# Experts stage: a Pool-to-VectorE handshake around the early token gathers

A Trainium2 kernel in raw Bass, reviewed for correctness before it was run.

## The reference

~~~python
import math
import jax
import jax.numpy as jnp
from jax import lax
import numpy as np
D_MODEL = 1024
BATCH = 1
SEQ = 1024
DEPTH = 2
N_MIXERS = 2
N_SWA_LAYERS = (DEPTH + 1) // 2
N_DIFF_LAYERS = DEPTH // 2
HEAD_DIM = 64
QBLK = 128
SWA_HEADS = D_MODEL // HEAD_DIM
SWA_KV_HEADS = SWA_HEADS // 4
SWA_GROUP = SWA_HEADS // SWA_KV_HEADS
WINDOW = 128
KBLK = QBLK + 2 * WINDOW
SWA_QKV_WIDTH = (SWA_HEADS + 2 * SWA_KV_HEADS) * HEAD_DIM
DIFF_HEADS = D_MODEL // (2 * HEAD_DIM)
DIFF_VDIM = 2 * HEAD_DIM
DIFF_QKV_WIDTH = 2 * DIFF_HEADS * HEAD_DIM * 2 + DIFF_HEADS * DIFF_VDIM
N_GROUPS = 4
EXPERTS_PER_GROUP = 8
N_EXPERTS = N_GROUPS * EXPERTS_PER_GROUP
TOP_K = 2
D_EXPERT = D_MODEL // 2
MOE_BLK = 128
NORM_EPS = 1e-6
SUBLN_EPS = 1e-5
kernel_name = "hybrid_swa_diffattn_hmoe_encoder"
def rmsnorm(x, g, eps=NORM_EPS):
    xf = x.astype(jnp.float32)
    y = xf * lax.rsqrt(jnp.mean(xf * xf, axis=-1, keepdims=True) + eps)
    return y.astype(x.dtype) * g
def alibi_slopes(n_heads):
    h = jnp.arange(1, n_heads + 1, dtype=jnp.float32)
    return jnp.exp2(-8.0 * h / n_heads)
def lambda_init_fn(layer_idx):
    return 0.8 - 0.6 * math.exp(-0.3 * layer_idx)
def windowed_gqa_attention(h, w_qkv, w_o, sink):
    b, s, _ = h.shape
    nb = s // QBLK
    qkv = h @ w_qkv
    q = qkv[..., :SWA_HEADS * HEAD_DIM]
    k = qkv[..., SWA_HEADS * HEAD_DIM:(SWA_HEADS + SWA_KV_HEADS) * HEAD_DIM]
    v = qkv[..., (SWA_HEADS + SWA_KV_HEADS) * HEAD_DIM:]
    q = q.reshape(b, s, SWA_KV_HEADS, SWA_GROUP, HEAD_DIM) * (HEAD_DIM ** -0.5)
    k = k.reshape(b, s, SWA_KV_HEADS, HEAD_DIM)
    v = v.reshape(b, s, SWA_KV_HEADS, HEAD_DIM)
    pad = ((0, 0), (WINDOW, WINDOW), (0, 0), (0, 0))
    kp = jnp.pad(k, pad)
    vp = jnp.pad(v, pad)
    qb = q.reshape(b, nb, QBLK, SWA_KV_HEADS, SWA_GROUP, HEAD_DIM).transpose(1, 0, 2, 3, 4, 5)
    slopes = alibi_slopes(SWA_HEADS).reshape(SWA_KV_HEADS, SWA_GROUP)[:, :, None, None]
    sink_l = sink.astype(jnp.float32).reshape(SWA_KV_HEADS, SWA_GROUP)[:, :, None, None]
    def block(args):
        qi, i = args
        start = i * QBLK
        kb = lax.dynamic_slice_in_dim(kp, start, KBLK, axis=1)
        vb = lax.dynamic_slice_in_dim(vp, start, KBLK, axis=1)
        qpos = start + jnp.arange(QBLK)
        kpos = start - WINDOW + jnp.arange(KBLK)
        dist = jnp.abs(qpos[:, None] - kpos[None, :])
        valid = (kpos[None, :] >= 0) & (kpos[None, :] < s) & (dist <= WINDOW)
        logits = jnp.einsum('bqkgd,bskd->bkgqs', qi, kb).astype(jnp.float32)
        logits = logits - slopes * dist.astype(jnp.float32)
        logits = jnp.where(valid, logits, -jnp.inf)
        m = jnp.maximum(jnp.max(logits, axis=-1, keepdims=True), sink_l)
        p = jnp.exp(logits - m)
        denom = jnp.sum(p, axis=-1, keepdims=True) + jnp.exp(sink_l - m)
        probs = (p / denom).astype(vb.dtype)
        return jnp.einsum('bkgqs,bskd->bqkgd', probs, vb)
    out = lax.map(block, (qb, jnp.arange(nb)))
    out = out.transpose(1, 0, 2, 3, 4, 5).reshape(b, s, SWA_HEADS * HEAD_DIM)
    return out @ w_o
def differential_attention(h, w_qkv, w_o, lam, subln_g, lambda_init):
    b, s, _ = h.shape
    nb = s // QBLK
    qk_w = 2 * DIFF_HEADS * HEAD_DIM
    qkv = h @ w_qkv
    q = qkv[..., :qk_w].reshape(b, s, DIFF_HEADS, 2, HEAD_DIM) * (HEAD_DIM ** -0.5)
    k = qkv[..., qk_w:2 * qk_w].reshape(b, s, DIFF_HEADS, 2, HEAD_DIM)
    v = qkv[..., 2 * qk_w:].reshape(b, s, DIFF_HEADS, DIFF_VDIM)
    lamf = lam.astype(jnp.float32)
    lam_full = (jnp.exp(jnp.sum(lamf[0] * lamf[1])) - jnp.exp(jnp.sum(lamf[2] * lamf[3]))
                + lambda_init)
    slopes = alibi_slopes(DIFF_HEADS)[None, :, None, None, None]
    kpos = jnp.arange(s)
    qb = q.reshape(b, nb, QBLK, DIFF_HEADS, 2, HEAD_DIM).transpose(1, 0, 2, 3, 4, 5)
    def block(args):
        qi, i = args
        qpos = i * QBLK + jnp.arange(QBLK)
        dist = jnp.abs(qpos[:, None] - kpos[None, :]).astype(jnp.float32)
        logits = jnp.einsum('bqhcd,bshcd->bhcqs', qi, k).astype(jnp.float32) - slopes * dist
        a = jax.nn.softmax(logits, axis=-1)
        wmap = a[:, :, 0] - lam_full * a[:, :, 1]
        return jnp.einsum('bhqs,bshe->bqhe', wmap.astype(v.dtype), v)
    o = lax.map(block, (qb, jnp.arange(nb)))
    o = o.transpose(1, 0, 2, 3, 4).reshape(b, s, DIFF_HEADS, DIFF_VDIM)
    o = rmsnorm(o, subln_g, eps=SUBLN_EPS) * (1.0 - lambda_init)
    return o.reshape(b, s, DIFF_HEADS * DIFF_VDIM) @ w_o
def hierarchical_moe(h, w_group, b_group, w_router, b_router, w_gate, w_up, w_down):
    b, s, d = h.shape
    x2 = h.reshape(b * s, d)
    n = x2.shape[0]
    lg = (x2 @ w_group + b_group).astype(jnp.float32)
    pg_all = jax.nn.softmax(lg, axis=-1)
    g = jnp.argmax(lg, axis=-1)
    pg = jnp.take_along_axis(pg_all, g[:, None], axis=1)[:, 0]
    le = (x2 @ w_router + b_router).astype(jnp.float32).reshape(n, N_GROUPS, EXPERTS_PER_GROUP)
    le = jnp.take_along_axis(le, g[:, None, None], axis=1)[:, 0]
    pe = jax.nn.softmax(le, axis=-1)
    top_p, top_i = lax.top_k(pe, TOP_K)
    top_p = top_p / jnp.sum(top_p, axis=-1, keepdims=True)
    weights = pg[:, None] * top_p
    eid = g[:, None] * EXPERTS_PER_GROUP + top_i
    flat_e = eid.reshape(-1)
    flat_w = weights.reshape(-1)
    flat_t = jnp.arange(n * TOP_K) // TOP_K
    order = jnp.argsort(flat_e)
    se, st, sw = flat_e[order], flat_t[order], flat_w[order]
    counts = jnp.zeros((N_EXPERTS,), jnp.int32).at[flat_e].add(1)
    padded = ((counts + MOE_BLK - 1) // MOE_BLK) * MOE_BLK
    start = jnp.cumsum(counts) - counts
    pend = jnp.cumsum(padded)
    pstart = pend - padded
    dest = pstart[se] + (jnp.arange(n * TOP_K) - start[se])
    cap = n * TOP_K + N_EXPERTS * MOE_BLK
    n_blocks = cap // MOE_BLK
    slot_tok = jnp.zeros((cap,), jnp.int32).at[dest].set(st)
    slot_w = jnp.zeros((cap,), x2.dtype).at[dest].set(sw.astype(x2.dtype))
    block_e = jnp.minimum(jnp.searchsorted(pend, jnp.arange(n_blocks) * MOE_BLK, side='right'),
                          N_EXPERTS - 1)
    xs = x2[slot_tok].reshape(n_blocks, MOE_BLK, d)
    def expert_block(args):
        xb, e = args
        hid = jax.nn.silu(xb @ w_gate[e]) * (xb @ w_up[e])
        return hid @ w_down[e]
    ys = lax.map(expert_block, (xs, block_e)).reshape(cap, d)
    out = jnp.zeros_like(x2).at[slot_tok].add(ys * slot_w[:, None])
    return out.reshape(b, s, d)
def setup_inputs(seed: int = 0) -> dict:
    key = jax.random.key(seed)
    ks = jax.random.split(key, 20)
    f32 = jnp.float32
    nrm = lambda k, shape, scale: jax.random.normal(k, shape, f32) * scale
    return {
        "x": jax.random.normal(ks[0], (BATCH, SEQ, D_MODEL), f32),
        "norm_mix": 1.0 + nrm(ks[1], (DEPTH, D_MODEL), 0.02),
        "norm_ffn": 1.0 + nrm(ks[2], (DEPTH, D_MODEL), 0.02),
        "swa_w_qkv": nrm(ks[3], (N_SWA_LAYERS, D_MODEL, SWA_QKV_WIDTH), D_MODEL ** -0.5),
        "swa_w_o": nrm(ks[4], (N_SWA_LAYERS, SWA_HEADS * HEAD_DIM, D_MODEL), (SWA_HEADS * HEAD_DIM) ** -0.5),
        "swa_sink": nrm(ks[5], (N_SWA_LAYERS, SWA_HEADS), 0.5),
        "diff_w_qkv": nrm(ks[6], (N_DIFF_LAYERS, D_MODEL, DIFF_QKV_WIDTH), D_MODEL ** -0.5),
        "diff_w_o": nrm(ks[7], (N_DIFF_LAYERS, DIFF_HEADS * DIFF_VDIM, D_MODEL), (DIFF_HEADS * DIFF_VDIM) ** -0.5),
        "diff_lambda": nrm(ks[8], (N_DIFF_LAYERS, 4, HEAD_DIM), 0.1),
        "diff_subln": 1.0 + nrm(ks[9], (N_DIFF_LAYERS, DIFF_VDIM), 0.02),
        "moe_w_group": nrm(ks[10], (DEPTH, D_MODEL, N_GROUPS), D_MODEL ** -0.5),
        "moe_b_group": nrm(ks[11], (DEPTH, N_GROUPS), 0.01),
        "moe_w_router": nrm(ks[12], (DEPTH, D_MODEL, N_EXPERTS), D_MODEL ** -0.5),
        "moe_b_router": nrm(ks[13], (DEPTH, N_EXPERTS), 0.01),
        "moe_w_gate": nrm(ks[14], (DEPTH, N_EXPERTS, D_MODEL, D_EXPERT), D_MODEL ** -0.5),
        "moe_w_up": nrm(ks[15], (DEPTH, N_EXPERTS, D_MODEL, D_EXPERT), D_MODEL ** -0.5),
        "moe_w_down": nrm(ks[16], (DEPTH, N_EXPERTS, D_EXPERT, D_MODEL), D_EXPERT ** -0.5),
        "final_norm": 1.0 + nrm(ks[17], (D_MODEL,), 0.02),
    }
def reference(x, norm_mix, norm_ffn, swa_w_qkv, swa_w_o, swa_sink, diff_w_qkv, diff_w_o,
              diff_lambda, diff_subln, moe_w_group, moe_b_group, moe_w_router, moe_b_router,
              moe_w_gate, moe_w_up, moe_w_down, final_norm):
    for i in range(DEPTH):
        hn = rmsnorm(x, norm_mix[i])
        j = i // N_MIXERS
        if i % N_MIXERS == 0:
            x = x + windowed_gqa_attention(hn, swa_w_qkv[j], swa_w_o[j], swa_sink[j])
        else:
            x = x + differential_attention(hn, diff_w_qkv[j], diff_w_o[j], diff_lambda[j],
                                           diff_subln[j], lambda_init_fn(i))
        x = x + hierarchical_moe(rmsnorm(x, norm_ffn[i]), moe_w_group[i], moe_b_group[i],
                                 moe_w_router[i], moe_b_router[i], moe_w_gate[i],
                                 moe_w_up[i], moe_w_down[i])
    return rmsnorm(x, final_norm)
_drawn_inputs = setup_inputs
def setup_inputs(seed=0):
    import zlib
    import numpy as np
    out = dict(_drawn_inputs(seed))
    spreads = {}
    factors = {}
    for name, (base, spread) in spreads.items():
        noise = np.random.default_rng([zlib.crc32(name.encode()), seed]).standard_normal(out[name].shape)
        drawn = base * np.exp(spread * noise) if base else spread * noise
        out[name] = jnp.asarray(drawn.astype(out[name].dtype))
    for name, factor in factors.items():
        out[name] = (out[name] * factor).astype(out[name].dtype)
    return out
~~~

## The kernel before

This version passed the check below.

Parts that the change does not touch are left out, as marked.

~~~python
import math
from contextlib import ExitStack
import concourse.bass as bass
from concourse import mybir
F32 = mybir.dt.float32
F32R = mybir.dt.float32r
I32 = mybir.dt.int32
ALU = mybir.AluOpType
ACT = mybir.ActivationFunctionType
AX = mybir.AxisListType.X
P = 128
T = 1024
D = 1024
NT = T // P
KD = D // P
HALF = 512
HEAD = 64
Q_SCALE = HEAD ** -0.5
NORM_EPS = 1e-6
SUBLN_EPS = 1e-5
MASKED = -1e30
HALVES = (slice(0, 64), slice(64, 128))
GROUPS = 4
PER_GROUP = 8
EXPERTS = GROUPS * PER_GROUP
HIDDEN = 512
KH = HIDDEN // P
TOP_K = 2
CAP = 96
SPARE = T * TOP_K // CAP
ROWS = EXPERTS + SPARE
COLS = ROWS + 2
EXTRA = 24
STEPS = T // CAP
PIECE = KD * HIDDEN // 2
EARLY = 4
# ... lines 37 to 43 left out
def wait_count(eng, sem, count):
    if not (isinstance(count, int) and count == 0):
        eng.wait_ge(sem, count)
def wait_apart(eng, sem, count, passed):
    eng.wait_ge(sem, count)
    eng.sem_inc(passed, 1)
class Trunk:
    def __init__(self, nc, stack):
        self.nc, self.stack, self.used = nc, stack, []
    def sem(self, name):
        handle = self.nc.alloc_semaphore(name=name)
        self.used.append(handle)
        return handle
    def lasting_sem(self, name):
        return self.nc.alloc_semaphore(name=name)
    def clear_semaphores(self):
        numbers = sorted(h.num for h in self.used)
        spans = []
        for n in numbers:
            if spans and spans[-1][1] == n:
                spans[-1][1] = n + 1
            else:
# ... lines 66 to 71 left out
        for h in self.used:
            self.nc.release_semaphore(h)
        self.used = []
def setup(t):
    nc = t.nc
    keep = t.stack.enter_context
    t.x = keep(nc.sbuf_tensor("x_res", [P, NT, D], F32))
    t.ident = keep(nc.sbuf_tensor("ident", [P, P], F32))
    t.zero_col = keep(nc.sbuf_tensor("zero_col", [P, 1], F32))
    t.eps_col = keep(nc.sbuf_tensor("eps_col", [P, 1], F32))
    t.weight = keep(nc.sbuf_tensor("choice_weight", [P, 2, NT], F32))
# ... lines 83 to 85 left out
    t.out_slot = keep(nc.sbuf_tensor("choice_slot", [P, 2 * NT], I32))
    t.shared = keep(nc.sbuf_tensor("shared", [P, 3 * 4 * 3 * P], F32))
# ... lines 88 to 100 left out
class Router:
    def __init__(self, t, keep):
        sb = lambda what, *shape: keep(t.nc.sbuf_tensor(f"router_{what}", [P, *shape], F32))
# ... lines 104 to 114 left out
class Gain:
    def __init__(self, t, keep):
        self.b, self.loaded = keep(t.nc.sbuf_tensor("gain_b", [P, D], F32)), t.lasting_sem("gain_loaded")
# ... lines 118 to 166 left out
class Norm:
# ... lines 168 to 206 left out
    def scalar(self, act, meanwhile=()):
        for tt in range(NT + 2):
# ... lines 209 to 219 left out
            if tt >= 2:
                done = tt - 2
                act.wait_ge(self.turned, done + 1)
                if self.tiles_T and done >= self.tiles_T:
                    act.wait_ge(self.used, done - self.tiles_T + 1)
                act.copy(self.tile_T(done) if self.tiles_T else self.hi[:, :, done * P:(done + 1) * P],
                         self.turned_tile(done)).then_inc(self.copied, 1)
    def vector(self, dve, meanwhile=(), second=None):
# ... lines 228 to 230 left out
        for tt in range(NT):
# ... lines 232 to 247 left out
            else:
                dve.scalar_tensor_tensor(
# ... lines 250 to 252 left out
                   .then_inc(self.hn_ready, 1)
            if not self.tiles_T and tt >= 2:
                self.low_part(dve, tt - 2)
            if 0 < tt - NT // 2 <= len(meanwhile):
# ... lines 257 to 273 left out
class Projections:
    COLS = 3 * P
# ... lines 276 to 282 left out
    def load(self, sp, step):
        raw = self.first_raw if isinstance(step, int) and step == 0 else self.raw
        at = 0
        for column, n in self.columns(step):
# ... lines 287 to 293 left out
    def high_part(self, act, step, j):
        first = isinstance(step, int) and step == 0
        if j == 0:
            act.wait_ge(self.loaded, 48 * step + 48)
# ... lines 298 to 301 left out
    def low_part(self, dve, step, j):
        first = isinstance(step, int) and step == 0
        dve.wait_ge(self.hi_done, 3 * step + j + 1)
        raw, cols = self.first_raw if first else self.raw, slice(j * P, (j + 1) * P)
        dve.tensor_tensor(self.lo[:, :, cols], raw[:, :, cols], self.hi[:, :, cols].bitcast(F32), ALU.subtract)\
           .then_inc(self.lo_done, 1)
    def tensor(self, pe, out, step, o, first, ks=range(KD)):
        j, n = self.order[o]
        if first and o == 0:
            for tt in range(NT - 2):
                self.norm.turn(pe, tt)
        if first and o == 1:
            self.norm.turn(pe, NT - 2)
            self.norm.turn(pe, NT - 1)
        if first and (o == 0 or (n == 1 and self.order[o - 1][1] == 0 and o < 4)):
            pe.wait_ge(self.norm.banks_read, (n + 1) * NT // 2)
        if n == 0 and 0 in ks:
            pe.wait_ge(self.lo_done, 3 * step + j + 1)
        cols, rows = slice(j * P, (j + 1) * P), slice(n * HALF, (n + 1) * HALF)
# ... lines 321 to 325 left out
class OutProjection:
# ... lines 327 to 356 left out
    def tensor(self, pe, tt):
        pe.wait_ge(self.o_lo_done, 2 * tt + 2)
        for k in range(KD):
# ... lines 360 to 362 left out
            for n in range(2):
                if k == 0 and tt >= 2:
                    pe.wait_ge(self.added, 2 * (tt - 2) + n + 1)
                cols = slice(n * HALF, (n + 1) * HALF)
# ... lines 367 to 377 left out
def windowed_attention(t, gain, w_qkv, w_o, sink, x_rows, args):
    nc = t.nc
    KV = 4
    QH = 4
    NQ = KV * QH
    WIN = 3 * P
# ... lines 384 to 386 left out
    TILES = sum(tiles)
    with ExitStack() as ctx:
        sb = lambda *a: ctx.enter_context(nc.sbuf_tensor(*a))
        S = ctx.enter_context(nc.psum_tensor("a0_S", [P, 4, HALF], F32))
        TO = ctx.enter_context(nc.psum_tensor("a0_TO", [P, 4, HALF], F32))
        TB, O = TO[:, 0:2, :], TO[:, 2:4, :]
# ... lines 393 to 427 left out
        with nc.Block() as block:
# ... lines 429 to 451 left out
            def _(act):
                norm.scalar(act, [lambda j=j: projections.high_part(act, 0, j) for j in range(3)])
                def group(g, last_group):
# ... lines 455 to 468 left out
                    for o in range(6):
# ... lines 470 to 478 left out
                        else:
                            for there in HALVES:
                                act.copy(k_hi[there, cols], out[0:64])
                            act.copy(kvT[:, cols], out).then_inc(hi_ready, 1)
                        if n == 1 and j < 2 and not last_group:
                            projections.high_part(act, g + 1, j)
                        if o in (3, 4):
                            exponentials(o - 3)
                    for i in range(NT):
# ... lines 488 to 494 left out
                        if i >= 1:
                            turned_out(i)
                        if i == 3 and not last_group:
                            projections.high_part(act, g + 1, 2)
                with act.Fori(0, KV - 1) as g:
# ... lines 500 to 509 left out
            def _(dve):
# ... lines 511 to 522 left out
                OWN = 4 + 5 * NT
# ... lines 524 to 531 left out
                def group(g, last_group):
# ... lines 533 to 596 left out
                    for i in range(2, NT):
# ... lines 598 to 600 left out
                        heads_out(i - 1)
                        if i in (2, 4) and not last_group:
                            projections.low_part(dve, g + 1, i // 2)
                    if last_group:
# ... lines 605 to 619 left out
            def _(pe):
                AHEAD, REST = {6: range(0, 2), 7: range(2, 3)}, range(3, KD)
                def group(g, first_group, last_group):
# ... lines 623 to 642 left out
                    def product(i):
# ... lines 644 to 660 left out
                        turn(1)
                        if i in AHEAD and not last_group:
                            projections.tensor(pe, projected(0), g + 1, 0, False, AHEAD[i])
                        if i >= 2:
# ... lines 665 to 670 left out
                    for o in range(6):
                        (j, n), out = projections.order[o], projected(o)
                        if o == 0 and not first_group:
                            projections.tensor(pe, out, g, o, False, REST)
                            continue
# ... lines 676 to 701 left out
def route(t, name, layer, moe):
    nc = t.nc
    NL = GROUPS + EXPERTS
    PAD = EXPERTS // 2
    PARTS = ((0, NT // 2), (NT // 2, NT))
    with ExitStack() as ctx:
        sb = lambda *a: ctx.enter_context(nc.sbuf_tensor(*a))
        ps = lambda *a: ctx.enter_context(nc.psum_tensor(*a))
# ... lines 710 to 744 left out
        diff, ex = v("diff", NT), moe.second_part
        pick = v("pick", 2, NT * EXPERTS)
        place, extra0, more = moe.place, v("extra0", 2 * NT), v("more", 2 * NT)
        over = v("over", EXPERTS * STEPS)
# ... lines 749 to 764 left out
        with nc.Block(no_gpsimd_drain=True) as block:
# ... lines 766 to 874 left out
            def _(dve):
# ... lines 876 to 948 left out
                own(ts_(expert[:, :], code[:, :, :].rearrange("p a b -> p (a b)"), -1.0, 64.0, ALU.mult, ALU.add))
                by_expert = pick[:, :, :].rearrange("p c (a b) -> p (c a) b", b=EXPERTS)
                over_slots = lambda a, n: a.unsqueeze(2).broadcast_to((P, 2 * NT, n))
                own(tt_(token_hot[:, :, :], hot[:, :, :].rearrange("p c (a b) -> p (c a) b", b=EXPERTS),
                        over_slots(token[:, :], EXPERTS), ALU.mult))
                dve.wait_ge(counted, 2)
                own(tt_(pick[:, :, :], hot[:, :, :], C_ps[:, 0:NT * EXPERTS].unsqueeze(1).broadcast_to((P, 2, NT * EXPERTS)), ALU.mult))
                own(red(place[:, :], by_expert, AX, ALU.add))
                def place_hots(c):
# ... lines 958 to 1003 left out
def differential_attention(t, w_qkv, w_o, lambda_init, x_rows, args):
    nc = t.nc
    HEADS = 8
    VD = 2 * HEAD
    QK = HEADS * 2 * HEAD
    SPAN = 2 * T - P
    with ExitStack() as ctx:
        sb = lambda *a: ctx.enter_context(nc.sbuf_tensor(*a))
        S = ctx.enter_context(nc.psum_tensor("a1_S", [P, 4, HALF], F32))
        TO = ctx.enter_context(nc.psum_tensor("a1_TO", [P, 4, HALF], F32))
        TB, O = TO[:, 0:2, :], TO[:, 2:4, :]
# ... lines 1015 to 1050 left out
        with nc.Block() as block:
# ... lines 1052 to 1071 left out
            def _(act):
# ... lines 1073 to 1078 left out
                def head(h, last_head):
# ... lines 1080 to 1093 left out
                    for o in range(6):
# ... lines 1095 to 1106 left out
                        else:
                            act.copy(vT[:, cols], out).then_inc(vT_ready, 1)
                            act.wait_ge(v_turned, 2 * h + n + 1)
                            act.copy(v_rows[:, 4 * n:4 * n + 4, :], TB[:, n, :].rearrange("p (a b) -> p a b", b=VD))\
                               .then_inc(v_rows_ready, 1)
                        if n == 1 and j < 2 and not last_head:
                            projections.high_part(act, h + 1, j)
                        if o == 4:
                            exponentials(0)
                    for i in range(NT):
# ... lines 1117 to 1123 left out
                        for b in range(2):
                            act.wait_ge(m_turned, 2 * n + b + 1)
                            act.copy(mixT[:, i % 2, b * HALF:(b + 1) * HALF], TB[:, b, :]).then_inc(mixT_ready, 1)
                        if i == 3 and not last_head:
                            projections.high_part(act, h + 1, 2)
                        if i >= 3:
# ... lines 1130 to 1145 left out
            def _(dve):
# ... lines 1147 to 1163 left out
                OWN = 2 * NT + 1
                def head(h, last_head):
# ... lines 1166 to 1195 left out
                    for o in range(6):
# ... lines 1197 to 1209 left out
                        if j < 2:
                            last.then_inc(parts_ready, 1)
                        if n == 1 and j < 2 and not last_head:
                            projections.low_part(dve, h + 1, j)
                        if o == 4:
                            biased_scores(0)
                            mix(0)
                    for i in range(NT):
# ... lines 1218 to 1221 left out
                        if i > 0:
                            mix(i)
                        if i == 4 and not last_head:
                            projections.low_part(dve, h + 1, 2)
                    head_out(NT - 2)
# ... lines 1227 to 1255 left out
            def _(pe):
                REST = range(4, KD)
                def head(h, first_head, last_head):
# ... lines 1259 to 1304 left out
                    for o in range(6):
                        (j, n), out = projections.order[o], projected(o)
                        if o == 4:
                            pe.wait_ge(parts_ready, 4 * h + 1)
                        projections.tensor(pe, out, h, o, first_head, REST if o == 0 and not first_head else range(KD))
                        if o == 4:
                            pe.wait_ge(parts_ready, 4 * h + 4)
# ... lines 1312 to 1336 left out
def final_norm(t, out):
    nc = t.nc
    BUFS = 8
    with ExitStack() as ctx:
        sb = lambda *a: ctx.enter_context(nc.sbuf_tensor(*a))
# ... lines 1342 to 1382 left out
class Experts:
    def __init__(self, t, name, w_gate, w_up, w_down, dram, ctx):
        nc = t.nc
        sb = lambda *a: ctx.enter_context(nc.sbuf_tensor(*a))
        self.t, self.name = t, name
        self.weights = (w_gate, w_up, w_down)
        self.hn_rows, self.out_rows = dram
        self.raw = [sb(f"{name}_raw_gate", [P, KD * HIDDEN], F32), t.shared[:, 0:KD * HIDDEN],
                    sb(f"{name}_raw_down", [P, KD * HIDDEN], F32)]
        self.table = sb(f"{name}_table", [CAP, EXPERTS + EXTRA], I32)
        self.control = sb(f"{name}_control", [1, COLS + 1], I32)
        self.xg = sb(f"{name}_xg", [CAP, D], F32)
        s = lambda what: t.sem(f"{name}_{what}")
        self.gathered = t.lasting_sem(f"{name}_gathered")
        names = ("gate", "up", "down")
        self.raw_loaded = [[s(f"{w}_loaded_{piece}") for piece in range(2)] for w in names]
        self.hi_done, self.lo_done = ([s(f"{w}_{n}") for w in names] for n in ("hi_done", "lo_done"))
        self.hi, self.lo = ([sb(f"{name}_{n}_{w}", [P, KD * HIDDEN], F32R) for w in names[:2]] for n in ("hi", "lo"))
        in_lo = lambda a, n: self.lo[1][:, a:a + 2 * NT * n].rearrange("p (c n) -> p c n", n=n)
        self.place_hot, self.token_hot = in_lo(0, CAP), in_lo(2 * NT * CAP, EXPERTS)
        self.place, self.row, self.token, self.slot_of_row = (
            sb(f"{name}_{what}", [P, 2 * NT], F32) for what in ("place", "row", "token", "slot_of_row"))
        self.count_up = sb(f"{name}_count_up", [P, CAP], F32)
        self.spare_ps = ctx.enter_context(nc.psum_tensor(f"{name}_spare", [P, HALF], F32))
        self.group_parts = sb(f"{name}_group_parts", [P, NT, GROUPS], F32)
        self.group_share, self.second_part, self.first_share = (
            sb(f"{name}_{what}", [P, NT], F32) for what in ("group_share", "second_part", "first_share"))
    def load(self, sp, w, piece, expert, to=None):
        to = w if to is None else to
        k = KH if w == 2 else KD
        cut = slice(piece * PIECE, (piece + 1) * PIECE)
        rows = self.weights[w][expert].rearrange("(p k) n -> p (k n)", k=k) if isinstance(expert, int) else \
            self.weights[w][bass.ds(expert, 1)].rearrange("e (p k) n -> p (e k n)", k=k)
        sp.dma_start(self.raw[to][:, cut], rows[:, cut]).then_inc(self.raw_loaded[to][piece], 16)
    def high_part(self, act, w, piece):
        cut = slice(piece * PIECE, (piece + 1) * PIECE)
        act.copy(self.hi[w][:, cut], self.raw[w][:, cut]).then_inc(self.hi_done[w], 1)
    def low_part(self, eng, w, b, piece):
        eng.wait_ge(self.hi_done[w], 2 * b + piece + 1)
        cut = slice(piece * PIECE, (piece + 1) * PIECE)
        eng.tensor_tensor(self.lo[w][:, cut], self.raw[w][:, cut], self.hi[w][:, cut].bitcast(F32), ALU.subtract)\
           .then_inc(self.lo_done[w], 1)
    def gather(self, pool, rows):
        pool.indirect_dma_start(out=self.xg[:, :], out_offset=None, in_=self.hn_rows,
                                in_offset=bass.IndirectOffsetOnAxis(rows, 0)).then_inc(self.gathered, 16)
    def run(self, load_next):
        t, nc, name = self.t, self.t.nc, self.name
        with ExitStack() as ctx:
            sb = lambda *a: ctx.enter_context(nc.sbuf_tensor(*a))
            ps = lambda *a: ctx.enter_context(nc.psum_tensor(*a))
            self.hi.append(sb(f"{name}_hi_down", [P, KH * D], F32R))
            self.lo.append(sb(f"{name}_lo_down", [P, KH * D], F32R))
            hi, lo, lo_done = self.hi, self.lo, self.lo_done
            in_down = lambda a, n: lo[2][:, a:a + 2 * NT * n].rearrange("p (c n) -> p c n", n=n)
            extra_place_hot, extra_token_hot = in_down(0, CAP), in_down(2 * NT * CAP, EXTRA)
            extra_row_hot = in_down(2 * NT * (CAP + EXTRA), EXTRA)
            pick, xg, gathered = sb(f"{name}_pick", [CAP, 1], I32), self.xg, self.gathered
            x_hi, x_lo = sb(f"{name}_x_hi", [P, KD * CAP], F32R), sb(f"{name}_x_lo", [P, KD * CAP], F32R)
            gated = sb(f"{name}_gated", [CAP, HIDDEN], F32)
            hid = sb(f"{name}_hid", [CAP, HIDDEN], F32)
            h_hi, h_lo = sb(f"{name}_h_hi", [P, KH * CAP], F32R), sb(f"{name}_h_lo", [P, KH * CAP], F32R)
            y = sb(f"{name}_y", [CAP, D], F32)
            G, U, HT = ps(f"{name}_G", [P, HALF], F32), ps(f"{name}_U", [P, HALF], F32), ps(f"{name}_HT", [P, HALF], F32)
            Y, XT = ps(f"{name}_Y", [P, 2, HALF], F32), ps(f"{name}_XT", [P, 2, HALF], F32)
            s = lambda what: t.sem(f"{name}_{what}")
            gate_done, up_done, down_done = s("gate_done"), s("up_done"), s("down_done")
            picked, x_turned, x_hi_done, x_lo_done = s("picked"), s("x_turned"), s("x_hi"), s("x_lo")
            gated_done, hid_done, h_turned, h_hi_done, h_lo_done = s("gated"), s("hid"), s("h_turned"), s("h_hi"), s("h_lo")
            pick_seen = s("pick_seen")
            extra_hot, extra_listed, extra_tabled, extra_ready, weighed = s("extra_hot"), s("extra_listed"), s("extra_tabled"), s("extra_ready"), s("weighed")
            extra_ps = self.spare_ps[0:CAP, 0:EXTRA]
            y_copied, y_stored = s("y_copied"), t.lasting_sem(f"{name}_y_stored")
            def steady_blocks(eng):
                return eng.value_load(self.control[0:1, 0:1], min_val=EXPERTS - 3, max_val=ROWS - 3)
            def in_turn(eng, step):
                last = steady_blocks(eng) + 2
                step(0, True, False)
                step(1, False, False)
                with eng.Fori(2, last) as b:
                    step(b, False, False)
                step(last, False, True)
                return last
            with nc.Block(no_gpsimd_drain=True) as block:
                @block.sync
                def _(sp):
                    def load(w, piece, b, expert):
                        sp.wait_ge(lo_done[w], 2 * b + piece - 1)
                        self.load(sp, w, piece, expert)
                    def expert_of(b):
                        return sp.value_load(self.control[0:1, bass.ds(b + 1, 1)], min_val=0, max_val=EXPERTS - 1)
                    last = steady_blocks(sp) + 2
                    for w in range(2):
                        for piece in range(2):
                            load(w, piece, 1, 1)
                    second = expert_of(2)
                    for w in range(2):
                        for piece in range(2):
                            load(w, piece, 2, second)
                    for piece in range(2):
                        load(2, piece, 1, 1)
                    with sp.Fori(2, last) as b:
                        following, expert = expert_of(b + 1), expert_of(b)
                        for w in range(2):
                            for piece in range(2):
                                load(w, piece, b + 1, following)
                        for piece in range(2):
                            load(2, piece, b, expert)
                    expert = expert_of(last)
                    for piece in range(2):
                        sp.wait_ge(lo_done[0], 2 * last + 1 + piece)
                        self.load(sp, 2, piece, expert, 0)
                    load_next(sp)
                @block.gpsimd
                def _(pool):
                    def gather_first(b):
                        pool.wait_ge(x_turned, 2 * b)
                        self.gather(pool, self.table[:, b:b + 1])
                    def gather(b):
                        pool.wait_ge(gathered, 16 * b)
                        pool.tensor_copy(pick[:, :], self.table[:, b:b + 1] if isinstance(b, int) else self.table[:, bass.ds(b, 1)])\
                            .then_inc(picked, 1)
                        pool.wait_ge(x_turned, 2 * b)
                        wait_apart(pool, picked, b - 3, pick_seen)
                        self.gather(pool, pick[:, :])
                    def store(b):
                        pool.wait_ge(y_copied, b + 1)
                        rows = self.out_rows.rearrange("(r c) n -> r c n", c=CAP)
                        pool.dma_start(rows[b] if isinstance(b, int) else rows[bass.ds(b, 1)].rearrange("r c n -> (r c) n"),
                                       y[:, :]).then_inc(y_stored, 16)
                    last = steady_blocks(pool) + 2
                    for b in range(1, 4):
                        gather_first(b)
                    store(0)
                    pool.wait_ge(extra_ready, 1)
                    with pool.Fori(2, last - 1) as b:
                        gather(b + 2)
                        store(b - 1)
                    for b in (last - 2, last - 1, last):
                        store(b)
                    wait_apart(pool, y_stored, 16 * (last + 1), pick_seen)
                    for m in range(EARLY):
                        gather_back(t, pool, m, t.first_back[m], t.first_gathered[m])
                def times(pe, out, left, right, K, N, piece):
                    (l_hi, l_lo), (r_hi, r_lo) = left, right
                    for k in range(piece * K // 2, (piece + 1) * K // 2):
                        rows = slice(k * CAP, (k + 1) * CAP)
                        for n in range(N // HALF):
                            cols = slice(k * N + n * HALF, k * N + (n + 1) * HALF)
                            pe.matmul(out[n], l_hi[:, rows], r_hi[:, cols], start=(k == 0), stop=False)
                            pe.matmul(out[n], l_lo[:, rows], r_hi[:, cols], start=False, stop=False)
                            last = pe.matmul(out[n], l_hi[:, rows], r_lo[:, cols], start=False, stop=(k == K - 1))
                    return last
                @block.tensor
                def _(pe):
                    def turn_x(b):
                        pe.wait_ge(gathered, 16 * (b + 1))
                        wait_count(pe, x_lo_done, 2 * b)
                        for half in range(2):
                            for k in range(4):
                                kk = 4 * half + k
                                last = pe.transpose(XT[:, half, k * CAP:(k + 1) * CAP], xg[:, kk * P:(kk + 1) * P],
                                                    t.ident[0:CAP, 0:CAP])
                            last.then_inc(x_turned, 1)
                    def turn_h(b):
                        pe.wait_ge(hid_done, b + 1)
                        wait_count(pe, h_lo_done, b)
                        for k in range(KH):
                            last = pe.transpose(HT[:, k * CAP:(k + 1) * CAP], hid[:, k * P:(k + 1) * P],
                                                t.ident[0:CAP, 0:CAP])
                        last.then_inc(h_turned, 1)
                    def down(b, last=False):
                        w = 0 if last else 2
                        pe.wait_ge(h_lo_done, b + 1)
                        wait_count(pe, y_copied, b)
                        for piece in range(2):
                            pe.wait_ge(lo_done[w], 2 * b + piece + (3 if last else 1))
                            times(pe, (Y[0:CAP, 0, :], Y[0:CAP, 1, :]), (h_hi, h_lo), (hi[w], lo[w]), KH, D, piece)\
                                .then_inc(down_done, 1)
                    def step(b, first, last):
                        if not first:
                            pe.wait_ge(gated_done, b)
                        for piece in range(2):
                            pe.wait_ge(x_lo_done, 2 * b + piece + 1)
                            pe.wait_ge(lo_done[0], 2 * b + piece + 1)
                            times(pe, (G[0:CAP, :],), (x_hi, x_lo), (hi[0], lo[0]), KD, HIDDEN, piece).then_inc(gate_done, 1)
                        if not first:
                            turn_h(b - 1)
                            pe.wait_ge(hid_done, b)
                        for piece in range(2):
                            pe.wait_ge(lo_done[1], 2 * b + piece + 1)
                            times(pe, (U[0:CAP, :],), (x_hi, x_lo), (hi[1], lo[1]), KD, HIDDEN, piece).then_inc(up_done, 1)
                        if not last:
                            turn_x(b + 1)
                        if first:
                            extra_table()
                        else:
# ... lines 1579 to 1613 left out
                        if not first:
                            h_part(b - 1)
                            split(0, b + 1, 0)
                        split(0, b + 1, 1)
                        if not last:
                            split(1, b + 1, 0)
                            x_part(b + 1)
                            split(1, b + 1, 1)
                        if not (first or last):
                            split(2, b, 0)
                        if not first:
                            y_part(b - 1)
                        if not (first or last):
                            split(2, b, 1)
                    x_part(0)
                    split(2, 0, 0, True)
                    split(2, 0, 1, True)
                    last = in_turn(act, step)
                    h_part(last)
                    y_part(last)
                @block.vector
                def _(dve):
                    def x_part(b):
                        for half in range(2):
                            dve.wait_ge(x_hi_done, 2 * b + half + 1)
                            cut = slice(half * 4 * CAP, (half + 1) * 4 * CAP)
                            dve.tensor_tensor(x_lo[:, cut], XT[:, half, 0:4 * CAP], x_hi[:, cut].bitcast(F32), ALU.subtract)\
                               .then_inc(x_lo_done, 1)
                    def h_part(b):
                        dve.wait_ge(h_hi_done, b + 1)
                        dve.tensor_tensor(h_lo[:, :], HT[:, 0:KH * CAP], h_hi[:, :].bitcast(F32), ALU.subtract)\
                           .then_inc(h_lo_done, 1)
                    def gate_times_up(b):
                        dve.wait_ge(gated_done, b + 1)
                        dve.wait_ge(up_done, 2 * b + 2)
                        dve.tensor_tensor(hid[:, :].rearrange("q (k p) -> q p k", k=KH), gated[:, :]
                                          .rearrange("q (p k) -> q p k", k=KH), U[0:CAP, :]
                                          .rearrange("q (p k) -> q p k", k=KH), ALU.mult).then_inc(hid_done, 1)
                    def first_step():
                        for piece in range(2):
                            self.low_part(dve, 0, 1, piece)
                        x_part(1)
                        gate_times_up(0)
                        for piece in range(2):
                            self.low_part(dve, 1, 1, piece)
                        dve.wait_ge(extra_tabled, 1)
                        dve.tensor_copy(self.table[:, EXPERTS:], extra_ps).then_inc(extra_ready, 1)
                        for piece in range(2):
                            self.low_part(dve, 2, 0, piece)
                    def choice_weights():
                        own = Step(dve, weighed)
                        own(dve.tensor_reduce(self.group_share[:, :], self.group_parts[:, :, :], AX, ALU.add))
                        own(dve.reciprocal(self.group_share[:, :], self.group_share[:, :]))
                        own(dve.tensor_scalar(self.first_share[:, :], self.second_part[:, :], 1.0, None, ALU.add))
                        own(dve.reciprocal(self.first_share[:, :], self.first_share[:, :]))
                        own(dve.tensor_tensor(t.weight[:, 0, :], self.group_share[:, :], self.first_share[:, :], ALU.mult))
                        dve.tensor_tensor(t.weight[:, 1, :], t.weight[:, 0, :], self.second_part[:, :], ALU.mult)
                    def step(b, first, last):
                        if first:
                            first_step()
                            return
                        h_part(b - 1)
                        self.low_part(dve, 0, b + 1, 0)
                        self.low_part(dve, 0, b + 1, 1)
                        if not last:
                            self.low_part(dve, 1, b + 1, 0)
                            x_part(b + 1)
                            self.low_part(dve, 1, b + 1, 1)
                        gate_times_up(b)
                        if not last:
                            self.low_part(dve, 2, b, 0)
                            self.low_part(dve, 2, b, 1)
                        if isinstance(b, int) and b == 1:
                            choice_weights()
                    def extra_hots():
                        own = Step(dve, extra_listed)
                        over_slots = lambda a, n: a.unsqueeze(2).broadcast_to((P, 2 * NT, n))
                        own(dve.tensor_tensor(extra_row_hot, over_slots(self.row[:, :], EXTRA),
                                              self.count_up[:, EXPERTS:EXPERTS + EXTRA].unsqueeze(1).broadcast_to((P, 2 * NT, EXTRA)),
                                              ALU.is_equal))
                        own(dve.tensor_tensor(extra_token_hot, extra_row_hot.bitcast(F32), over_slots(self.token[:, :], EXTRA), ALU.mult))
                        own(dve.scalar_tensor_tensor(out=self.slot_of_row[:, :], in0=self.row[:, :], scalar=float(CAP),
                                                     in1=self.place[:, :], op0=ALU.mult, op1=ALU.add))
                        dve.tensor_copy(t.out_slot[:, :], self.slot_of_row[:, :])
                        dve.tensor_tensor(extra_place_hot, self.place[:, :].unsqueeze(2).broadcast_to((P, 2 * NT, CAP)),
                                          self.count_up[:, :].unsqueeze(1).broadcast_to((P, 2 * NT, CAP)), ALU.is_equal)\
                           .then_inc(extra_hot, 1)
                    x_part(0)
                    self.low_part(dve, 0, 0, 1)
                    for piece in range(2):
                        self.low_part(dve, 1, 0, piece)
                    extra_hots()
                    last = in_turn(dve, step)
                    h_part(last)
def mixture(t, name, args, layer, load_next):
    with ExitStack() as ctx:
        moe = Experts(t, name, args["moe_w_gate"][layer], args["moe_w_up"][layer], args["moe_w_down"][layer],
                      t.dram, ctx)
        route(t, f"{name}r", layer, moe)
        moe.run(load_next)
def program(nc, args, out, stages=99):
    with ExitStack() as stack:
        t = Trunk(nc, stack)
        dram = lambda n, shape, dt: nc.dram_tensor(n, shape, dt, kind="Internal").ap()
        t.dram = (dram("hn_rows", (T, D), F32), dram("out_rows", (ROWS * CAP, D), F32))
        setup(t)
        if stages >= 1:
            windowed_attention(t, args["norm_mix"][0:1, :], args["swa_w_qkv"][0], args["swa_w_o"][0],
                               args["swa_sink"][0:1, :], args["x"][0], args)
        if stages >= 2:
            def for_attention(sp):
                t.gain.load(sp, args["norm_mix"][1:2, :])
                load_lambda(t, sp, args["diff_lambda"][0], args["diff_subln"][0])
            mixture(t, "m0", args, 0, for_attention)
            t.clear_semaphores()
        if stages >= 3:
            differential_attention(t, args["diff_w_qkv"][0], args["diff_w_o"][0], 0.8 - 0.6 * math.exp(-0.3), dram("x_rows", (T, D), F32), args)
        if stages >= 4:
            mixture(t, "m1", args, 1, lambda sp: t.gain.load(sp, args["final_norm"].unsqueeze(0)))
        if stages >= 5:
            return final_norm(t, out)
        stored = t.sem("out_stored")
        with nc.Block() as block:
            @block.sync
            def _(sp):
                for tt in range(NT):
                    sp.dma_start(out[0, tt * P:(tt + 1) * P, :], t.x[:, tt, :]).then_inc(stored, 16)
                sp.wait_ge(stored, 16 * NT)
_INS = ("x", "norm_mix", "norm_ffn", "swa_w_qkv", "swa_w_o", "swa_sink", "diff_w_qkv", "diff_w_o", "diff_lambda",
        "diff_subln", "moe_w_group", "moe_b_group", "moe_w_router", "moe_b_router", "moe_w_gate", "moe_w_up",
        "moe_w_down", "final_norm")
def kernel(**inputs):
# ... lines 1746 to 1750 left out
    for name in _INS:
        a = np.ascontiguousarray(inputs[name])
        arrays[f"in_{name}_dram"] = a
        args[name] = nc.dram_tensor(f"in_{name}_dram", a.shape, mybir.dt.from_np(a.dtype), kind="ExternalInput").ap()
    out = nc.dram_tensor("out_0_dram", (1, T, D), F32, kind="ExternalOutput").ap()
# ... lines 1756 to 1759 left out
~~~

## The change

The change makes VectorE hold back part of its second expert step until GpSimd has issued the gather of token block 3, the fourth gather counting from block 0. GpSimd marks that point with a small memset of `pick`, a buffer it already owns and has not yet used, and the memset's completion raises the new semaphore `fourth_asked`. VectorE waits for it once, between the two halves of the gate-weight residual for block 2. GpSimd then gets its turn on the SBUF interface it shares with VectorE before VectorE's long two-input subtractions resume; no computed value changes.

~~~diff
--- before.py
+++ after.py
@@ -1447,9 +1447,9 @@
             s = lambda what: t.sem(f"{name}_{what}")
             gate_done, up_done, down_done = s("gate_done"), s("up_done"), s("down_done")
             picked, x_turned, x_hi_done, x_lo_done = s("picked"), s("x_turned"), s("x_hi"), s("x_lo")
             gated_done, hid_done, h_turned, h_hi_done, h_lo_done = s("gated"), s("hid"), s("h_turned"), s("h_hi"), s("h_lo")
-            pick_seen = s("pick_seen")
+            pick_seen, fourth_asked = s("pick_seen"), s("fourth_asked")
             extra_hot, extra_listed, extra_tabled, extra_ready, weighed = s("extra_hot"), s("extra_listed"), s("extra_tabled"), s("extra_ready"), s("weighed")
             extra_ps = self.spare_ps[0:CAP, 0:EXTRA]
             y_copied, y_stored = s("y_copied"), t.lasting_sem(f"{name}_y_stored")
             def steady_blocks(eng):
@@ -1511,8 +1511,9 @@
                                        y[:, :]).then_inc(y_stored, 16)
                     last = steady_blocks(pool) + 2
                     for b in range(1, 4):
                         gather_first(b)
+                    pool.memset(pick[:, :], 0).then_inc(fourth_asked, 1)
                     store(0)
                     pool.wait_ge(extra_ready, 1)
                     with pool.Fori(2, last - 1) as b:
                         gather(b + 2)
@@ -1673,8 +1674,10 @@
                             first_step()
                             return
                         h_part(b - 1)
                         self.low_part(dve, 0, b + 1, 0)
+                        if isinstance(b, int) and b == 1:
+                            dve.wait_ge(fourth_asked, 1)
                         self.low_part(dve, 0, b + 1, 1)
                         if not last:
                             self.low_part(dve, 1, b + 1, 0)
                             x_part(b + 1)
~~~

## The check

The check is the build for the chip, then a run in the instruction-level simulator with its race detector on. The run must end, and the outputs must be finite and agree with the reference within bounds. The ways it can end:

A. it passes
B. a data race: two accesses to the same memory (SBUF, PSUM or DRAM) that nothing orders, a PSUM bank conflict among them
C. a semaphore race: a wait that different increments can meet, or an increment or clear that is not ordered with a wait and can change what the wait sees
D. deadlock or hang: instructions wait on each other for ever, whether the build finds the cycle, the simulator stops, or the run times out
E. NaN or inf turns up in an output or on the way
F. wrong values: finite, but they differ from the reference by more than the check allows
G. a read of memory that was never written or still holds another tile's data, or an access out of bounds
H. the build refuses the kernel: no space, an operand or instruction that the hardware rules do not allow, or a check of the builder such as low-precision accumulation
I. the chip stops the program with an error

## The review, before the run

**Deadlock is the first risk.** VectorE now waits on GpSimd, which waits on TensorE, which waits on VectorE.

- The memset follows `gather_first(3)`, which waits for `x_turned >= 6`. That means `turn_x(0)`, `turn_x(1)` and `turn_x(2)`, and the last sits in TensorE's `step(1)` after the up product.
- TensorE needs the following to get there:
  - `gated_done >= 1`
  - `x_lo_done >= 4`
  - `lo_done[0] >= 4`
  - `hid_done >= 1`
  - `lo_done[1] >= 4`
  - `gathered >= 48`
- VectorE's share is `x_part(0)`, `x_part(1)`, the low parts of blocks 0 and 1 for gate and up, and `gate_times_up(0)`. All come before or within `first_step()`, so they precede the new wait.
- `gathered >= 48` needs gathers 0 to 2. `gather_first(2)` waits for `x_turned >= 4`, raised by `turn_x(1)` in TensorE's step 0.
- `extra_table()` needs only `extra_hot`, which is raised before `in_turn`.
- `down(0)` comes after `turn_x(2)`. Nothing up to `turn_x(2)` needs `low_part(0, 2, 1)`, which is the operation held back.
- In VectorE's step 1, `h_part(0)` and `low_part(0, 2, 0)` stand before the wait and are unchanged. The memset stands before `store(0)`, so the wait does not depend on `y_copied`.

The wait graph is acyclic.

**Counts.** `fourth_asked` has one increment and one wait for 1. The wait is guarded by `isinstance(b, int) and b == 1`. `in_turn` calls `step(1, False, False)` once with a Python int, and the `Fori` body passes a register, so no loop trip repeats the wait. No other increment can meet it.

**Clear and reuse.** The semaphore comes from `t.sem` under the mixture's name, so it is cleared and released after m0 with the others. VectorE waits for the increment before the block ends, so `no_gpsimd_drain=True` leaves none outstanding at the clear. One more semaphore in each half of the program is unlikely to exhaust the 256 on the core, of which some are reserved.

**`pick`.** This is the place that deserves the least trust.

- The first three gathers index with `self.table[:, b:b + 1]`, so none of them reads `pick` while the memset writes it.
- The next access is `pool.tensor_copy(pick...)` in `gather(4)`, after `gathered >= 64`, `y_copied >= 1` and `extra_ready >= 1`. None of these implies by semaphore that the memset is complete: gather 3 was issued before it, and `extra_ready` comes from `first_step`.
- What orders the two writes is Pool program order. Both cover the same 96 partitions and one column, so each Q7 core overwrites only its own bytes. The Trainium skill's TensorE page calls GpSimd strictly FIFO within each Q7. The warning on its GPSIMD page concerns reading partitions that another core wrote, which does not occur here.
- A detector that demanded a semaphore even for two writes in order on one engine would object. That is the residual chance for B.
- The indirect DMA that reads `pick` still follows `wait_apart(pool, picked, b - 3, pick_seen)`, which is 1 for block 4. That proves the copy finished, and the older memset on the same cores with it. Only the copy raises `picked`, so its counts are unshifted.

**Earlier use of the same SBUF bytes.** The memset is now the first write of `pick`. It comes after route's block has closed and after three rounds of gather and transpose, so an alias with a route buffer still in use is improbable.

**Other buffers.** `raw[0]`, `hi[0]` and `lo[0]` keep their increments and waits. The load of block 3 gate weights still waits for `lo_done[0] >= 5` and `6`, and these arrive in the same order. `xg` is protected by `x_turned` as before.

**Build.** `pick` is an I32 SBUF tile of `[CAP, 1]`, and a zero memset on GpSimd is ordinary. Two consecutive VectorE waits before one instruction already occur in `gate_times_up`.

**Numerics.** No arithmetic changes. The zeros are replaced before any gather uses them.

Chances: A 0.75, B 0.15, C 0.02, D 0.03, E 0.005, F 0.01, G 0.01, H 0.02, I 0.005.

Forecast: A

## The result

The version failed with a data race.

~~~text
RaceCondition: Single-core race (core 0)
WRITE(m0_pick) without proper synchronization with prior op WRITE(m0_pick) which is Pool instruction #30, but this WRITE is only synchronized with Pool instructions through #25.
Prior Instruction I-4356 :  PL Memset out=[dt.int32@m0_pick_set:[[1, 96], [1, 1]]] mode=Const constant=0  update:S[m0_fourth_asked]++1
Current Instruction I-4370 :  PL TensorCopy out=[dt.int32@m0_pick_set:[[1, 96], [1, 1]]] in=[dt.int32@m0_table_set:R[Pool_tmp_4373][[56, 96], [1, 1]]]  update:S[m0_picked]++1
~~~

## The repair

A later version passed the same check. Against the failing version:

~~~diff
--- before.py
+++ after.py
@@ -1507,18 +1507,19 @@
                     def store(b):
                         pool.wait_ge(y_copied, b + 1)
                         rows = self.out_rows.rearrange("(r c) n -> r c n", c=CAP)
                         pool.dma_start(rows[b] if isinstance(b, int) else rows[bass.ds(b, 1)].rearrange("r c n -> (r c) n"),
                                        y[:, :]).then_inc(y_stored, 16)
                     last = steady_blocks(pool) + 2
                     for b in range(1, 4):
                         gather_first(b)
                     pool.memset(pick[:, :], 0).then_inc(fourth_asked, 1)
+                    pool.wait_ge(fourth_asked, 1)
                     store(0)
                     pool.wait_ge(extra_ready, 1)
                     with pool.Fori(2, last - 1) as b:
                         gather(b + 2)
                         store(b - 1)
                     for b in (last - 2, last - 1, last):
                         store(b)
                     wait_apart(pool, y_stored, 16 * (last + 1), pick_seen)
                     for m in range(EARLY):
~~~

## Why

The change added a second kind of write to `pick` and ordered it against the next one by Pool program order alone. The two lines that collide both run on Pool:

- `pool.memset(pick[:, :], 0).then_inc(fourth_asked, 1)`
- `pool.tensor_copy(pick[:, :], ...)` in `gather(b)`, which raises `picked`

The tool names exactly this pair. The prior instruction is a `PL Memset` of 96 partitions by one int32, updating `m0_fourth_asked`. The current one is a `PL TensorCopy` to the same bytes, updating `m0_picked`. Its source has a register offset and row pitch 56, which is `EXPERTS + EXTRA` = 32 + 24. It is therefore the `bass.ds(b, 1)` form in the `Fori`.

Between the memset and the first copy, which is `gather(4)` when the loop's `b` is 2, Pool passes three waits. None proves the memset finished.

- `pool.wait_ge(y_copied, b + 1)` in `store(0)` waits for ScalarE's copy of block 0.
- `pool.wait_ge(extra_ready, 1)` is met by VectorE in `first_step()`. That precedes VectorE's `dve.wait_ge(fourth_asked, 1)` in `step(1)`, so it carries no news of the memset.
- `pool.wait_ge(gathered, 16 * b)` is 64, the completion of gathers 0 to 3. Gather 3 was issued before the memset.

VectorE does learn that the memset finished, but nothing carries that back to Pool before the copy. Pool's proven history therefore ends before the memset: "only synchronized with Pool instructions through #25", while the memset is #30. The detector does not take the issue order of these two Pool instructions as completion.

The earlier version had no such gap. Each copy into `pick` was ordered after the one before it. `gather(b)` starts by waiting for `gathered` to reach `16 * b`, which includes the previous gather. From block 4 on, that gather was issued only after `wait_apart(pool, picked, b - 3, pick_seen)` had seen its own copy finish. The memset stands outside this chain, because gathers 1 to 3 were issued before it.

The repair is one line, `pool.wait_ge(fourth_asked, 1)`, directly after the memset. Pool now waits for the memset's own completion increment, so every later Pool instruction is synchronized past it. This is a cure and not a way of hiding the report, because a real completion is waited for. The wait does not lower the semaphore, so VectorE's wait for 1 is still met. It cannot deadlock by itself, since the memset ahead of it needs nothing further. Its place before `store(0)` is not essential; anywhere between the memset and the loop's first `gather` would order the pair (not run).

The VectorE wait, its guard and its placement between the two gate residuals need no change. The repaired version keeps them as they were and passes.

The evidence does not settle which Pool instruction #25 is. The report does not print the loop trip either; that it is the first copy rests on code order. The run stopped in m0, so m1's identical code is shown clean only by the repaired version's pass.

## On a chip

No harm is shown, and it looks unlikely: the Trainium skill's GPSIMD reference says each Q7 core serves the same 16 partitions of every instruction and starts the next when it has finished its share, and here each core overwrites only its own bytes. If the memset did land after the copy and before the next gather read `pick`, that gather would fetch row 0 for those slots and could give wrong values. No run on a chip is shown.

## The review in hindsight

The review found the right pair and the right gap, then chose A. It listed the three waits and wrote "None of these implies by semaphore that the memset is complete", which is the tool's complaint in other words.

The step that went wrong is "What orders the two writes is Pool program order." It answered whether the silicon would keep the order, with the per-core FIFO rule. The check includes a race detector, and the review assumed without support that this detector credits issue order on one engine. It then left that as "the residual chance for B", at 0.15.

The code gave some warning the other way. `wait_apart(pool, picked, b - 3, pick_seen)` makes Pool wait on its own copy, though there a DMA reads the copy next. `Step(dve, weighed)` wraps a chain of VectorE instructions in `choice_weights` with a semaphore. Most directly, every earlier pair of writes to `pick` was already ordered through `gathered`. A new write outside that chain, whose semaphore only another engine waited on, should have moved most of the weight to B.

The deadlock trace and the counts for `fourth_asked` were sound: the repaired version keeps the same VectorE wait and passes.

## What to carry to other kernels

When a marker instruction is added to raise a semaphore, treat its output as a real write and order it against the next write of those bytes, even when both writes run on Pool. Ask which wait on the issuing engine proves the marker finished; a wait on another engine helps only if something carries that knowledge back in time. This race detector did not accept program order between two Pool writes, so silicon that keeps the order is no reason to forecast a pass.
